# A change to a kernel

A Trainium2 kernel in Tile. Each change is traced through the code before it is run; then its result is given, and at the end why.

## The inputs

From the reference program:

~~~python
D_MODEL = 1024
BATCH = 1
SEQ = 1024
DEPTH = 1
D_MIX = D_MODEL
ATT_HEADS = 8
ATT_KV_HEADS = 2
ATT_HEAD_DIM = D_MIX // 16
ATT_WIDTH = ATT_HEADS * ATT_HEAD_DIM
ATT_KV_WIDTH = ATT_KV_HEADS * ATT_HEAD_DIM
WINDOW = 128
MLSTM_HEADS = 4
MLSTM_WIDTH = D_MIX - ATT_WIDTH
MLSTM_HEAD_DIM = MLSTM_WIDTH // MLSTM_HEADS
MLSTM_CHUNK = 64
QK_CONV_WIDTH = 4
IN_COLS = ATT_WIDTH + 2 * ATT_KV_WIDTH + 4 * MLSTM_WIDTH + 2 * MLSTM_HEADS
X_HEADS = 4
X_HEAD_DIM = D_MODEL // X_HEADS
MEM_LEN = 256
D_FF = 2816
FFN_CONV_WIDTH = 3
RMS_EPS = 1e-6
NEG_BIG = -1e30
kernel_name = 'hybrid_swa_mlstm_convffn_block'
_drawn_inputs = setup_inputs
def setup_inputs(seed: int = 0) -> dict:
    key = jax.random.key(seed)
    ks = jax.random.split(key, 22)
    f32 = jnp.float32
    def nrm(k, shape, scale):
        return jax.random.normal(k, shape, f32) * scale
    def gain(k, shape):
        return 1.0 + 0.02 * jax.random.normal(k, shape, f32)
    L = DEPTH
    f_bias = jnp.linspace(3.0, 6.0, MLSTM_HEADS, dtype=f32)
    return {
        'x': nrm(ks[0], (BATCH, SEQ, D_MODEL), 1.0),
        'mem': nrm(ks[1], (BATCH, MEM_LEN, D_MODEL), 1.0),
        'norm_mix_g': gain(ks[2], (L, D_MODEL)),
        'w_in': nrm(ks[3], (L, D_MODEL, IN_COLS), D_MODEL ** -0.5),
        'b_gate_if': jnp.concatenate(
            [nrm(ks[4], (L, MLSTM_HEADS), 0.1),
             f_bias[None] + nrm(ks[5], (L, MLSTM_HEADS), 0.1)], axis=-1),
        'conv_qk_w': nrm(ks[6], (L, QK_CONV_WIDTH, 2 * MLSTM_WIDTH), QK_CONV_WIDTH ** -0.5),
        'conv_qk_b': nrm(ks[7], (L, 2 * MLSTM_WIDTH), 0.02),
        'attn_sinks': nrm(ks[8], (L, ATT_HEADS), 0.5),
        'w_out': nrm(ks[9], (L, D_MIX, D_MODEL), D_MIX ** -0.5),
        'norm_xattn_g': gain(ks[10], (L, D_MODEL)),
        'norm_mem_g': gain(ks[11], (L, D_MODEL)),
        'wq_x': nrm(ks[12], (L, D_MODEL, X_HEADS * X_HEAD_DIM), D_MODEL ** -0.5),
        'wkv_x': nrm(ks[13], (L, D_MODEL, 2 * X_HEADS * X_HEAD_DIM), D_MODEL ** -0.5),
        'wo_x': nrm(ks[14], (L, X_HEADS * X_HEAD_DIM, D_MODEL), D_MODEL ** -0.5),
        'norm_ffn_g': gain(ks[15], (L, D_MODEL)),
        'w_up': nrm(ks[16], (L, D_MODEL, 2 * D_FF), D_MODEL ** -0.5),
        'conv_ffn_w': nrm(ks[17], (L, FFN_CONV_WIDTH, D_FF), FFN_CONV_WIDTH ** -0.5),
        'conv_ffn_b': nrm(ks[18], (L, D_FF), 0.02),
        'w_down': nrm(ks[19], (L, D_FF, D_MODEL), D_FF ** -0.5),
        'norm_final_g': gain(ks[20], (D_MODEL,)),
    }
def setup_inputs(seed=0):
    import zlib
    import numpy as np
    out = dict(_drawn_inputs(seed))
    spreads = {}
    factors = {'norm_mix_g': 7.131,
     'conv_qk_b': 42.356,
     'attn_sinks': 39.88,
     'norm_xattn_g': 8.0,
     'norm_mem_g': 8.0,
     'norm_ffn_g': 10.735,
     'conv_ffn_b': 30.078,
     'norm_final_g': 25.684}
    for name, (base, spread) in spreads.items():
        noise = np.random.default_rng([zlib.crc32(name.encode()), seed]).standard_normal(out[name].shape)
        drawn = base * np.exp(spread * noise) if base else spread * noise
        out[name] = jnp.asarray(drawn.astype(out[name].dtype))
    for name, factor in factors.items():
        out[name] = (out[name] * factor).astype(out[name].dtype)
    return out
~~~

## The kernel

This version passes the check below. Parts that the changes do not touch are left out, as marked.

~~~python
from contextlib import ExitStack
import concourse.bass as bass
import concourse.tile as tile
from concourse import mybir
from concourse.masks import make_identity
from concourse._compat import with_exitstack
F32 = mybir.dt.float32
F32R = mybir.dt.float32r
AF = mybir.ActivationFunctionType
ALU = mybir.AluOpType
AX = mybir.AxisListType
PSUM = bass.MemoryType.PSUM
DRAM = bass.MemoryType.DRAM
P = 128
S = 1024
D = 1024
KT = D // P
NB = S // P
HALF = 512
NM = 256
FF = 2816
NFF = FF // P
EPS = 1e-6
AH = 8
HD = 64
MH = 4
MD = 128
XH = 4
# ... lines 29 to 34 stand in the diff
    tc: tile.TileContext,
    x, mem, norm_mix_g, w_in, b_gate_if, conv_qk_w, conv_qk_b, attn_sinks,
    w_out, norm_xattn_g, norm_mem_g, wq_x, wkv_x, wo_x, norm_ffn_g, w_up,
# ... lines 38 to 44 stand in the diff
    scr = ctx.enter_context(tc.tile_pool(name="scr", bufs=1, space=DRAM))
    mm = ctx.enter_context(tc.tile_pool(name="mm", bufs=3, space=PSUM))
    sm = ctx.enter_context(tc.tile_pool(name="sm", bufs=5, space=PSUM))
    def slot(name, dt=F32, pool=None):
        return (pool or big).tile([P, SLOT], dt, tag="t", name=name)
    def full(name, dt=F32, pool=None):
        return slot(name, dt, pool)[:, :S]
    def ps_mm(name):
        return mm.tile([P, HALF], F32, tag="mm", name=name)
    def ps_sm(name):
        return sm.tile([P, HALF], F32, tag="sm", name=name)
    ident = const.tile([P, P], F32, name="ident")
    make_identity(nc, ident)
    ones = const.tile([P, P], F32, name="ones")
# ... lines 59 to 86 stand in the diff
        raw = wpool.tile([P, WSLOT], F32, tag="raw", name=f"raw{wi[0]}")
        hi = wpool.tile([P, WSLOT], F32R, tag="ws", name=f"whi{wi[0]}", bufs=6)
# ... lines 89 to 96 stand in the diff
        hi, lo = load_w([(lambda t: t.rearrange("p (k c) -> p k c", k=kn), src)], kn * n)
        return [t[:, :kn * n].rearrange("p (k c) -> p k c", k=kn) for t in (hi, lo)]
    def three(ps, whi, wlo, ahi, alo, first, last, wstat=True):
        if wstat:
            T.matmul(ps, lhsT=whi, rhs=ahi, start=first, stop=False)
            T.matmul(ps, lhsT=whi, rhs=alo, start=False, stop=False)
            T.matmul(ps, lhsT=wlo, rhs=ahi, start=False, stop=last)
        else:
# ... lines 105 to 111 stand in the diff
            nn = min(HALF, n - h0)
            ps = ps_mm(f"{name}_{h0}")
            ks = order or range(len(act))
            for k in ks:
# ... lines 116 to 121 stand in the diff
            A.copy(hi, ps)
            V.tensor_tensor(lo, ps, hi.bitcast(F32), op=ALU.subtract)
# ... lines 124 to 129 stand in the diff
        G.tensor_tensor(dst, dst, mhalf[:, 0:1].broadcast_to([P, n]) if n > NB else mhalf[:, :n], op=ALU.pow)
    x2d = x[0]
    xT_d = scr.tile([KT, P, S], F32, name="xT_d")
    x1_d = scr.tile([KT, P, S], F32, name="x1_d")
    gate_d = scr.tile([8, S], F32, name="gate_d")
    r1 = const.tile([P, NB], F32, name="r1")
    hT = [(full(f"hh{k}", F32R), full(f"hl{k}", F32R)) for k in range(KT)]
# ... lines 137 to 165 stand in the diff
            pr = ps_sm(f"p{name}{h0}")
            for i in range(4):
                dg = const.tile([P, P], F32, tag="dg", name=f"dg{name}{h0}_{i}", bufs=2)
                V.tensor_scalar(dg, ident, r[:, h0 * 4 + i:h0 * 4 + i + 1], None, op0=ALU.mult)
                T.matmul(pr[:, i * P:(i + 1) * P], lhsT=ones, rhs=dg, start=True, stop=True)
            V.tensor_copy(dst[:, h0 * HALF:(h0 + 1) * HALF], pr)
        return dst
    rbc = broadcast_r(r1, "rbc")
    win = w_in[0]
# ... lines 175 to 197 stand in the diff
        V.scalar_tensor_tensor(e, fg, -1.0, fg, op0=ALU.mult, op1=ALU.max)
        A.activation(e, e, AF.Exp, scale=-1.0)
        z = const.tile([P, NB, 4], F32, name="z")
        V.tensor_scalar(z, e, 2.0, None, op0=ALU.add)
        V.reciprocal(z, z)
        V.tensor_tensor(z, z, e, op=ALU.mult)
        z2 = const.tile([P, NB, 4], F32, name="z2")
        V.tensor_tensor(z2, z, z, op=ALU.mult)
# ... lines 206 to 209 left out
        V.scalar_tensor_tensor(pl, pl, 1.0, z, op0=ALU.add, op1=ALU.mult)
        V.tensor_scalar(fg, fg, 0.0, None, op0=ALU.min)
# ... lines 212 to 214 left out
        for dst, src in ((iT, lambda i: gat[:, i, 0:4]), (lfT, lambda i: fg[:, i, :])):
            for h0 in range(2):
                pg = ps_sm("pg")
# ... lines 218 to 221 left out
        V.tensor_tensor_scan(mrun, lfT, iT, 0.0, op0=ALU.add, op1=ALU.max)
# ... lines 223 to 226 left out
        V.tensor_tensor_scan(bcum, rst, lfT, 0.0, op0=ALU.mult, op1=ALU.add)
        gA = full("gA")[0:4, :]
        V.tensor_tensor(gA, bcum, mrun, op=ALU.subtract)
        G.dma_start(gate_d[0:4, :], gA)
        gB = full("gB")[0:4, :]
        V.tensor_tensor(gB, iT, bcum, op=ALU.subtract)
# ... lines 233 to 238 left out
        A.activation(gW, gW, AF.Exp)
        G.dma_start(gate_d[4:8, :], gW)
        A.activation(mrun, mrun, AF.Exp, scale=-1.0)
        tok = const.tile([P, 2, NB, 4], F32, name="tok")
        pg = ps_sm("pgt")
        for j, src in enumerate((gB, mrun)):
            for i in range(NB):
                o = j * 32 + i * 4
# ... lines 247 to 254 stand in the diff
                ci = s_ * 4 + h
                u = full(f"u{ci}")
                for ps, h0, nn in dense_T(w_cols(win, 768 + ci * P, P), hT, f"pmq{ci}"):
                    V.tensor_tensor(u[:, h0:h0 + nn], ps, rbc[:, h0:h0 + nn], op=ALU.mult)
                acc = full(f"acc{ci}")
                A.activation(acc, u, AF.Identity, scale=col(C_QK + 3 * 8 + ci), bias=col(B_QK + ci))
                for d in (1, 2, 3):
                    V.scalar_tensor_tensor(acc[:, d:], u[:, :S - d], col(C_QK + (3 - d) * 8 + ci), acc[:, d:],
                                           op0=ALU.mult, op1=ALU.add)
                A.activation(acc, acc, AF.Silu)
                qk.append(acc)
# ... lines 266 to 275 stand in the diff
                        sl = slice(i * P, (i + 1) * P)
                        for k in range(KT):
                            whi, wlo = parts[k // 4]
                            three(ps[:, 0:256], whi[:, k % 4, :], wlo[:, k % 4, :], hT[k][0][:, sl],
                                  hT[k][1][:, sl], k == 0, k == KT - 1, wstat=False)
                        for hh in (h, h + 1):
                            sp = ps[:, (hh - h) * P:(hh - h + 1) * P]
                            if which == 0:
# ... lines 284 to 290 left out
            W = abc.rearrange("p (c t) -> p c t", t=P)
# ... lines 292 to 299 left out
            for hf in range(2):
# ... lines 301 to 318 left out
                for ci in range(4):
                    c = hf * 4 + ci
                    sl = slice(c * P, (c + 1) * P)
                    cs = slice(ci * P, (ci + 1) * P)
# ... lines 323 to 335 left out
                        C = Cn
                    dn = ap.tile([P, 1], F32, tag="dn", name=f"dn{h}_{c}", bufs=4)
                    V.tensor_copy(dn, pn[:, 128:129])
                    V.scalar_tensor_tensor(dn, dn, -1.0, dn, op0=ALU.mult, op1=ALU.max)
                    V.tensor_tensor(dn, dn, tok[:, 1, c, h:h + 1], op=ALU.max)
                    V.reciprocal(dn, dn)
                    ho = ap.tile([P, P], F32, tag="ho", name=f"ho{h}_{c}", bufs=3)
# ... lines 343 to 351 stand in the diff
               allow_small_or_imprecise_dtypes=True)
        for h in range(AH):
            V.tensor_scalar(bias8[:, h, :], dist, -8.0 * 2.0 ** -(h + 1), None, op0=ALU.mult)
        G.affine_select(bias8, bias8, pattern=[[0, AH], [-1, 2 * P]], compare_op=ALU.is_ge,
                        fill=-8e30, base=P, channel_multiplier=1)
        G.affine_select(bias8, bias8, pattern=[[0, AH], [1, 2 * P]], compare_op=ALU.is_ge,
                        fill=-8e30, base=-1, channel_multiplier=-1)
        held, pos = None, [None]
        for j in range(4):
            srcq = [win[:, c:c + HD].rearrange("(k p) c -> p k c", p=P) for c in (HD * j, 256 + HD * j)]
# ... lines 362 to 371 stand in the diff
                lows = [0 if n else P for n in (n0, n0 + 1)]
                tag = f"{j}_{n0}"
                st = ap.tile([P, 24], F32, tag="st", name=f"st{tag}", bufs=4)
                mx, nm, sums, es, den, rd = [
                    st[:, 4 * q:4 * q + 4].rearrange("p (g b) -> p g b", g=2) for q in range(6)]
                sS = []
                for g in range(2):
                    gs = slice(g * HD, (g + 1) * HD)
                    pss = ps_sm(f"ps{tag}_{g}").rearrange("p (b c) -> p b c", b=2)
                    sg_ = ap.tile([P, HALF], F32, tag="w2", name=f"sS{tag}_{g}", bufs=8)
# ... lines 382 to 389 stand in the diff
                                               0.125, -1e30, ALU.add, ALU.max, mx[:, g, b_:b_ + 1])
                V.scalar_tensor_tensor(nm, mx, -1.0, nskj.unsqueeze(2).broadcast_to([P, 2, 2]),
                                       op0=ALU.mult, op1=ALU.min)
                V.tensor_tensor(es, nm, skj.unsqueeze(2).broadcast_to([P, 2, 2]), op=ALU.add)
                A.activation(es, es, AF.Exp)
                for g in range(2):
                    for b_ in range(2):
                        lo = lows[b_]
                        A.activation(sS[g][:, b_, lo:], sS[g][:, b_, lo:], AF.Exp, bias=nm[:, g, b_:b_ + 1],
                                     accum_out=sums[:, g, b_:b_ + 1])
# ... lines 400 to 402 left out
            def values(n0, got, j=j):
                lows, tag, rd, sS = got
                hf = n0 // 4
                if n0 % 4 == 0:
                    pos[0] = ps_sm(f"po{j}_{hf}")
                po = pos[0]
                for g in range(2):
                    gs = slice(g * HD, (g + 1) * HD)
                    pt = ps_sm(f"pt{tag}_{g}").rearrange("p (b k c) -> p b k c", b=2, k=2)
                    pT = ap.tile([P, HALF], F32, tag="w2", name=f"pT{tag}_{g}", bufs=8)
                    pT = pT.rearrange("p (b k c) -> p b k c", b=2, k=2)
                    for b_ in range(2):
                        lo = lows[b_]
# ... lines 416 to 419 left out
                    if lows[0]:
                        A.copy(pT[:, 0, 1, :], pt[:, 0, 1, :])
                        A.copy(pT[:, 1], pt[:, 1])
                    else:
                        A.copy(pT, pt)
                    for b_ in range(2):
                        n, k0 = n0 + b_, lows[b_] // P
                        for kc in range(k0, 2):
# ... lines 428 to 434 stand in the diff
                    held()
                held = lambda n0=n0, got=got, f=values: f(n0, got)
        held()
    ep = ctx.enter_context(tc.tile_pool(name="ep", bufs=6, reuse_waits="tile"))
    hm = [slot(f"hm{q}", F32R, ep)[:, :S].rearrange("p (k m) -> p k m", k=4) for q in range(4)]
    wkv = wkv_x[0]
    mn = []
    for i in range(2):
# ... lines 443 to 446 left out
        A.activation(sq, t, AF.Square, accum_out=rm)
        rstd_of(rm, rm)
        A.activation(t, t, AF.Copy, scale=rm)
        mn.append(t)
    for k in range(KT):
        pt = ps_sm(f"ptm{k}")
        for i in range(2):
# ... lines 454 to 464 stand in the diff
            sl = slice(h0, h0 + HALF)
            split_psum(src[:, sl], hi[:, sl], lo[:, sl], gain)
        return hi, lo
    def residual_in(dram, ct, name, pool=None):
        t = full(name, pool=pool)
        nc.sync.dma_start(t, dram[ct])
        return t
    def square_sum(acc, src, first):
        if first:
            A.activation(acc, src, AF.Square)
        else:
            t = full("sqt")
            w = src.shape[1]
            A.activation(t[:, :w], src, AF.Square)
            G.tensor_tensor(acc, acc, t[:, :w], op=ALU.add)
    def rstd_cols(acc, name):
        pr = ps_sm(f"pr_{name}")
        for i in range(NB):
            T.matmul(pr[:, i:i + 1], lhsT=acc[:, i * P:(i + 1) * P], rhs=ones[:, 0:1], start=True, stop=True)
        r = const.tile([P, NB], F32, name=f"r_{name}")
        V.tensor_copy(r, pr[:, 0:NB])
# ... lines 486 to 492 stand in the diff
    late = []
    for ct in range(KT):
        c0 = ct * P
        views = []
        for j in range(4):
            for s_, r0 in ((0, HD * j), (HD, 256 + HD * j)):
                views.append((lambda t, j=j, s_=s_: t[s_:s_ + HD, j * P:(j + 1) * P], wout[r0:r0 + HD, c0:c0 + P]))
# ... lines 500 to 503 left out
        x1 = residual_in(xT_d, ct, f"x1_{ct}")
        for ps, h0, nn in dense_T(w, cs_, f"py{ct}", order=order):
            sl = slice(h0, h0 + nn)
            V.tensor_tensor(x1[:, sl], ps, x1[:, sl], op=ALU.add)
            square_sum(sqx[:, sl], x1[:, sl], ct == 0)
        A.dma_start(x1_d[ct], x1)
        late.append((ct, x1))
# ... lines 511 to 521 stand in the diff
            split_psum(ps, kx[ct // 4][:, ct % 4, :], kx[2 + ct // 4][:, ct % 4, :])
    vx = [full(f"vx{q}", F32R) for q in range(4)]
    for hf in range(2):
        pss = [ps_mm(f"pvx{hf}_{m}") for m in range(2)]
        for kk in range(4):
            whi, wlo = w_cols(wkv, 1024 + hf * HALF, HALF, k0=2 * kk, kn=2)
            for m in range(2):
                for k in range(2):
                    kg = 2 * kk + k
                    three(pss[m], whi[:, k, :], wlo[:, k, :], hmk[kg][0][:, m * P:(m + 1) * P],
# ... lines 532 to 537 stand in the diff
        for h in range(XH):
            qx = []
            for s_ in range(2):
                ct = 2 * h + s_
                hi, lo = full(f"qxh{ct}", F32R), full(f"qxl{ct}", F32R)
# ... lines 543 to 549 stand in the diff
                st = xp.tile([P, 8], F32, tag="st", name=f"st{tag}", bufs=4)
                mx, nm, sums, rd = [st[:, 2 * q:2 * q + 2] for q in range(4)]
                sS = xp.tile([P, 2, NM], F32, tag="sS", name=f"sS{tag}", bufs=3)
                for ii in range(2):
                    sl = slice((i0 + ii) * P, (i0 + ii + 1) * P)
                    for s_ in range(2):
                        ct = 2 * h + s_
# ... lines 557 to 560 left out
                for ii in range(2):
                    A.activation(sS[:, ii, :], pss[:, ii, :], AF.Exp, bias=nm[:, ii:ii + 1],
                                 scale=rxs[:, i0 + ii:i0 + ii + 1], accum_out=sums[:, ii:ii + 1])
# ... lines 564 to 567 left out
            def values(i0, got, h=h, o2=o2):
                tag, sS = got
                hf = i0 // 4
# ... lines 571 to 573 left out
                pt = ps_sm(f"pt{tag}").rearrange("p (m i t) -> p m i t", m=2, i=2)
                for m in range(2):
                    for ii in range(2):
                        T.transpose(pt[:, m, ii, :], sS[:, ii, m * P:(m + 1) * P], ident)
                sl = slice((i0 % 4) * P, (i0 % 4 + 2) * P)
                split_psum(pt.rearrange("p m i t -> p m (i t)"), ath[:, :, sl], atl[:, :, sl])
                if i0 % 4 == 2:
                    for d in range(2):
                        po = ps_sm(f"pox{h}_{hf}_{d}")
# ... lines 583 to 589 stand in the diff
                    held()
# ... lines 591 to 597 stand in the diff
    for ct in range(KT):
        w = w_cols(wo_x[0], ct * P, P)
        xr = residual_in(x1_d, ct, f"x2_{ct}", ep if ct < 6 else None)
        for ps, h0, nn in dense_T(w, os_, f"pyx{ct}"):
            sl = slice(h0, h0 + nn)
            V.tensor_tensor(xr[:, sl], ps, xr[:, sl], op=ALU.add)
            square_sum(sqf[:, sl], xr[:, sl], ct == 0)
        x2.append(xr)
        late.append((ct, xr))
# ... lines 607 to 625 stand in the diff
            V.tensor_tensor(acc[:, sl], ps, acc[:, sl], op=ALU.mult)
            A.copy(hi[:, sl], acc[:, sl])
            V.tensor_tensor(lo[:, sl], acc[:, sl], hi[:, sl].bitcast(F32), op=ALU.subtract)
# ... lines 629 to 682 stand in the diff
        'norm_xattn_g', 'norm_mem_g', 'wq_x', 'wkv_x', 'wo_x', 'norm_ffn_g', 'w_up', 'conv_ffn_w',
        'conv_ffn_b', 'w_down', 'norm_final_g']
_OUTS = [((1, 1024, 1024), 'float32')]
def kernel(**inputs):
    import numpy as _np
    import concourse.bacc as _bacc
    import concourse.tile as _tile
# ... lines 690 to 693 left out
    for name in _INS:
        a = _np.ascontiguousarray(inputs[name])
        arrays[f"in_{name}_dram"] = a
        args.append(nc.dram_tensor(f"in_{name}_dram", a.shape, _mybir.dt.from_np(a.dtype), kind="ExternalInput").ap())
    for i, (shape, dtype) in enumerate(_OUTS):
        dt = _mybir.dt.from_np(_np.dtype(dtype))
        args.append(nc.dram_tensor(f"out_{i}_dram", shape, dt, kind="ExternalOutput").ap())
# ... lines 701 to 705 left out
~~~

## The check

Each version is built for the chip and then run in the instruction-level simulator with its race detector on. The run must end, and the outputs must be finite and agree with the reference within bounds. A version can fail by a data race, a semaphore race, a deadlock, NaN or inf, wrong values, a read of memory that it has not written, or a refusal by the build. The simulator fills memory that was never written with NaN and refuses most reads of bytes that still belong to an earlier tile. Tile gives a tile its slot at its first write; tiles of one tag take their slots in the order in which the code first writes them, while other ready work may be reordered; a deadlock over slots is found when the kernel is built.

## Change 1, to the kernel above

~~~diff
--- before.py
+++ after.py
@@ -29,6 +29,19 @@
 SLOT = 1032
 WSLOT = 1088
 FGROUPS = [4, 4, 4, 4, 4, 2]
+class Pinned:
+    on = False
+    def __init__(self, tc, eng):
+        self.tc, self.eng, self.last = tc, eng, None
+    def __getattr__(self, name):
+        f = getattr(self.eng, name)
+        def call(*a, **k):
+            ins = f(*a, **k)
+            if Pinned.on:
+                self.tc.keep_in_program_order(ins)
+                self.last = ins.ins
+            return ins
+        return call
 @with_exitstack
 def kernel_body(
     ctx: ExitStack,
@@ -38,7 +51,7 @@
     conv_ffn_w, conv_ffn_b, w_down, norm_final_g, out,
 ):
     nc = tc.nc
-    V, A, G, T = nc.vector, nc.scalar, nc.gpsimd, nc.tensor
+    V, A, G, T = [Pinned(tc, e) for e in (nc.vector, nc.scalar, nc.gpsimd, nc.tensor)]
     const = ctx.enter_context(tc.tile_pool(name="const", bufs=1))
     wpool = ctx.enter_context(tc.tile_pool(name="wpool", bufs=3))
     big = ctx.enter_context(tc.tile_pool(name="big", bufs=33, reuse_waits="tile"))
@@ -59,28 +72,40 @@
     V.memset(ones, 1.0)
     mhalf = const.tile([P, NB], F32, name="mhalf")
     V.memset(mhalf, -0.5)
-    rowsA = const.tile([72, P], F32, name="rowsA")
-    rowsB = const.tile([88, P], F32, name="rowsB")
-    for r0, src in ((0, norm_mix_g), (8, norm_xattn_g), (16, norm_mem_g), (24, norm_ffn_g)):
-        A.dma_start(rowsA[r0:r0 + 8, :], src.rearrange("o (k p) -> (o k) p", p=P))
-    A.dma_start(rowsA[32:64, :], conv_qk_w.rearrange("o t (k p) -> (o t k) p", p=P))
-    A.dma_start(rowsA[64:72, :], conv_qk_b.rearrange("o (k p) -> (o k) p", p=P))
-    A.dma_start(rowsB[0:66, :], conv_ffn_w.rearrange("o t (k p) -> (o t k) p", p=P))
-    A.dma_start(rowsB[66:88, :], conv_ffn_b.rearrange("o (k p) -> (o k) p", p=P))
+    warm = const.tile([P, 1], F32, name="warm")
+    A.activation(warm, ones[:, 0:1], AF.Square)
+    gmix = const.tile([8, P], F32, name="gmix")
+    A.dma_start(gmix, norm_mix_g.rearrange("o (k p) -> (o k) p", p=P))
     vec = const.tile([P, 160], F32, name="vec")
-    pv = ps_sm("pvec")
-    T.transpose(pv[:, 0:72], rowsA, ident[0:72, 0:72])
-    T.transpose(pv[:, 72:160], rowsB, ident[0:88, 0:88])
-    V.tensor_copy(vec, pv[:, 0:160])
+    pv = ps_sm("pvec0")
+    T.transpose(pv[:, 0:8], gmix, ident[0:8, 0:8])
+    V.tensor_copy(vec[:, 0:8], pv[:, 0:8])
     def col(i):
         return vec[:, i:i + 1]
     G_MIX, G_X, G_MEM, G_FFN, C_QK, B_QK, C_FF, B_FF = 0, 8, 16, 24, 32, 64, 72, 138
+    def small_vectors():
+        rowsA = const.tile([64, P], F32, name="rowsA")
+        rowsB = const.tile([88, P], F32, name="rowsB")
+        for r0, src in ((0, norm_xattn_g), (8, norm_mem_g), (16, norm_ffn_g)):
+            G.dma_start(rowsA[r0:r0 + 8, :], src.rearrange("o (k p) -> (o k) p", p=P))
+        G.dma_start(rowsA[24:56, :], conv_qk_w.rearrange("o t (k p) -> (o t k) p", p=P))
+        G.dma_start(rowsA[56:64, :], conv_qk_b.rearrange("o (k p) -> (o k) p", p=P))
+        G.dma_start(rowsB[0:66, :], conv_ffn_w.rearrange("o t (k p) -> (o t k) p", p=P))
+        G.dma_start(rowsB[66:88, :], conv_ffn_b.rearrange("o (k p) -> (o k) p", p=P))
+        G.dma_start(bgate, b_gate_if.partition_broadcast(P).rearrange("q o n -> q (o n)"))
+        G.dma_start(sink, attn_sinks.partition_broadcast(P).rearrange("q o n -> q (o n)"))
+        vec_rows.extend([rowsA, rowsB])
+    vec_rows = []
+    def vector_columns():
+        rowsA, rowsB = vec_rows
+        pv = ps_sm("pvec")
+        T.transpose(pv[:, 0:64], rowsA, ident[0:64, 0:64])
+        T.transpose(pv[:, 64:152], rowsB, ident[0:88, 0:88])
+        V.tensor_copy(vec[:, 8:160], pv[:, 0:152])
+        V.tensor_scalar(nsink, sink, -1.0, None, op0=ALU.mult)
     bgate = const.tile([P, 8], F32, name="bgate")
-    A.dma_start(bgate, b_gate_if.partition_broadcast(P).rearrange("q o n -> q (o n)"))
     sink = const.tile([P, 8], F32, name="sink")
-    A.dma_start(sink, attn_sinks.partition_broadcast(P).rearrange("q o n -> q (o n)"))
     nsink = const.tile([P, 8], F32, name="nsink")
-    V.tensor_scalar(nsink, sink, -1.0, None, op0=ALU.mult)
     wi = [0]
     def load_w(views, width):
         wi[0] += 1
@@ -89,8 +114,12 @@
         lo = wpool.tile([P, WSLOT], F32R, tag="ws", name=f"wlo{wi[0]}", bufs=6)
         for fn, src in views:
             nc.sync.dma_start(fn(raw[:, :width]), src)
-        A.copy(hi[:, :width], raw[:, :width])
-        G.tensor_tensor(lo[:, :width], raw[:, :width], hi[:, :width].bitcast(F32), op=ALU.subtract)
+        with ExitStack() as after:
+            if wi[0] <= 3:
+                for eng in (A, G):
+                    after.enter_context(tc.issue_after(eng.last))
+            A.copy(hi[:, :width], raw[:, :width])
+            G.tensor_tensor(lo[:, :width], raw[:, :width], hi[:, :width].bitcast(F32), op=ALU.subtract)
         return hi, lo
     def w_cols(w, c0, n, k0=0, kn=KT):
         src = w[k0 * P:(k0 + kn) * P, c0:c0 + n].rearrange("(k p) c -> p k c", p=P)
@@ -105,7 +134,7 @@
             T.matmul(ps, lhsT=ahi, rhs=whi, start=first, stop=False)
             T.matmul(ps, lhsT=ahi, rhs=wlo, start=False, stop=False)
             T.matmul(ps, lhsT=alo, rhs=whi, start=False, stop=last)
-    def dense_T(w, act, name, n=S, order=None):
+    def dense_T(w, act, name, n=S, order=None, mid=None):
         whi, wlo = w
         res = []
         for h0 in range(0, n, HALF):
@@ -116,6 +145,8 @@
                 three(ps[:, :nn], whi[:, k, :], wlo[:, k, :],
                       act[k][0][:, h0:h0 + nn], act[k][1][:, h0:h0 + nn], k == ks[0], k == ks[-1])
             res.append((ps[:, :nn], h0, nn))
+            if mid is not None and h0 == 0:
+                mid()
         return res
     def split_psum(ps, hi, lo, scale=None):
         if scale is None:
@@ -124,6 +155,11 @@
         else:
             A.activation(hi, ps, AF.Copy, scale=scale)
             V.scalar_tensor_tensor(lo, ps, scale, hi.bitcast(F32), op0=ALU.mult, op1=ALU.subtract)
+    def split_full(src, name):
+        hi, lo = full(name + "h", F32R), full(name + "l", F32R)
+        A.copy(hi, src)
+        V.tensor_tensor(lo, src, hi.bitcast(F32), op=ALU.subtract)
+        return hi, lo
     def rstd_of(dst, src):
         G.tensor_scalar(dst, src, 1.0 / D, EPS, op0=ALU.mult, op1=ALU.add)
         n = dst.shape[1]
@@ -137,29 +173,89 @@
     ssq = const.tile([P, NB], F32, name="ssq")
     xn = []
     for i in range(NB):
-        t = full(f"xn{i}")
-        nc.sync.dma_start(t, x2d[i * P:(i + 1) * P, :])
-        xn.append(t)
-    for hf in range(2):
+        xn.append(full(f"xn{i}"))
+    vraw = [full(f"vraw{kk}")[:, :784].rearrange("p (k c) -> p k c", k=2) for kk in range(4)]
+    def load_x(hf):
+        for i in range(hf * 4, hf * 4 + 4):
+            nc.sync.dma_start(xn[i], x2d[i * P:(i + 1) * P, :])
+    Pinned.on = True
+    load_x(0)
+    for kk in range(4):
+        rows = w_in[0][2 * kk * P:2 * (kk + 1) * P, :].rearrange("(k p) c -> p k c", p=P)
+        nc.sync.dma_start(vraw[kk][:, :, 0:256], rows[:, :, 1792:2048])
+        nc.sync.dma_start(vraw[kk][:, :, 256:384], rows[:, :, 640:768])
+        nc.sync.dma_start(vraw[kk][:, :, 384:392], rows[:, :, 2816:2824])
+    load_x(1)
+    small_vectors()
+    junk = full("junk")
+    xs = {}
+    def squares(hf):
+        for i in range(hf * 4, hf * 4 + 4):
+            A.activation(junk, xn[i], AF.Square, accum_out=ssq[:, i:i + 1])
+        hs = slice(hf * 4, hf * 4 + 4)
+        rstd_of(r1[:, hs], ssq[:, hs])
+    def transposed(hf, k):
         sl = slice(hf * HALF, (hf + 1) * HALF)
+        pt = ps_sm(f"ptx{hf}_{k}")
+        for i in range(4):
+            T.transpose(pt[:, i * P:(i + 1) * P], xn[hf * 4 + i][:, k * P:(k + 1) * P], ident)
+        hi, lo = hT[k][0][:, sl], hT[k][1][:, sl]
+        if k % 2 == 0:
+            t = wpool.tile([P, WSLOT], F32, tag="ws", name=f"xs{hf}_{k}", bufs=6)
+            xs[hf] = t[:, :S].rearrange("p (k t) -> p k t", k=2)
+        if k % 4 == 1:
+            xg = full(f"xg{hf}_{k}")[:, :HALF]
+            A.activation(xg, pt, AF.Copy, scale=col(G_MIX + k))
+            A.copy(hi, xg)
+            G.tensor_tensor(lo, xg, hi.bitcast(F32), op=ALU.subtract)
+        else:
+            split_psum(pt, hi, lo, col(G_MIX + k))
+        if k % 4 == 2:
+            A.copy(xs[hf][:, k % 2, :], pt)
+        else:
+            V.tensor_copy(xs[hf][:, k % 2, :], pt)
+        if k % 2:
+            nc.sync.dma_start(xT_d[k - 1:k + 1].rearrange("k p t -> p k t")[:, :, sl], xs[hf])
+    squares(0)
+    vparts = []
+    for k in range(KT):
+        transposed(0, k)
+        if k % 2:
+            n, raw = k // 2, vraw[k // 2]
+            hi, lo = [full(f"v{q}{n}", F32R)[:, :784].rearrange("p (k c) -> p k c", k=2) for q in ("hi", "lo")]
+            A.copy(hi, raw)
+            (V if n == 3 else G).tensor_tensor(lo, raw, hi.bitcast(F32), op=ALU.subtract)
+            vparts.append((hi, lo))
+    vs = full("vs").rearrange("p (i c) -> p i c", c=P)
+    gat = const.tile([P, NB, 8], F32, name="gat")
+    va = [None] * MH
+    sg = [None] * MH
+    def value_tile(h):
+        va[h] = slot(f"va{h}")[:, :NB * 129].rearrange("p (c d) -> p c d", c=NB)
+        V.memset(va[h][:, :, 128:129], 1.0)
+    for h in (0, 1):
+        value_tile(h)
+    def first_values(i):
+        ps = ps_mm(f"pvg{i}")
+        sl = slice(i * P, (i + 1) * P)
         for k in range(KT):
-            pt = (ps_mm if k % 2 else ps_sm)(f"ptx{hf}_{k}")
-            for i in range(4):
-                T.transpose(pt[:, i * P:(i + 1) * P], xn[hf * 4 + i][:, k * P:(k + 1) * P], ident)
-            hi, lo = hT[k][0][:, sl], hT[k][1][:, sl]
-            xs = full(f"xs{hf}_{k}")[:, :HALF]
-            if k % 2:
-                xg = full(f"xg{hf}_{k}")[:, :HALF]
-                A.activation(xg, pt, AF.Copy, scale=col(G_MIX + k))
-                A.copy(hi, xg)
-                G.tensor_tensor(lo, xg, hi.bitcast(F32), op=ALU.subtract)
-            else:
-                split_psum(pt, hi, lo, col(G_MIX + k))
-            V.tensor_copy(xs, pt)
-            nc.sync.dma_start(xT_d[k][:, sl], xs)
-    for i in range(NB):
-        A.activation(xn[i], xn[i], AF.Square, accum_out=ssq[:, i:i + 1])
-    rstd_of(r1, ssq)
+            whi, wlo = vparts[k // 2]
+            three(ps[:, 0:392], whi[:, k % 2, :], wlo[:, k % 2, :], hT[k][0][:, sl], hT[k][1][:, sl],
+                  k == 0, k == KT - 1, wstat=False)
+        for h in (0, 1):
+            A.activation(va[h][:, i, 0:128], ps[:, h * P:(h + 1) * P], AF.Copy, scale=r1[:, i:i + 1])
+        V.tensor_scalar(vs[:, i, :], ps[:, 256:384], r1[:, i:i + 1], None, op0=ALU.mult)
+        V.scalar_tensor_tensor(gat[:, i, :], ps[:, 384:392], r1[:, i:i + 1], bgate,
+                               op0=ALU.mult, op1=ALU.add)
+    squares(1)
+    for i in range(4):
+        first_values(i)
+        transposed(1, 2 * i)
+        transposed(1, 2 * i + 1)
+    vector_columns()
+    Pinned.on = False
+    for i in range(4, NB):
+        first_values(i)
     def broadcast_r(r, name):
         dst = full(name)
         for h0 in range(2):
@@ -175,23 +271,6 @@
     cat = [None] * KT
     with ExitStack() as actx:
         ap = actx.enter_context(tc.tile_pool(name="ap", bufs=1, reuse_waits="tile"))
-        vs = full("vs").rearrange("p (i c) -> p i c", c=P)
-        gat = const.tile([P, NB, 8], F32, name="gat")
-        srcv = win[:, 640:768].rearrange("(k p) c -> p k c", p=P)
-        srcg = win[:, 2816:2824].rearrange("(k p) c -> p k c", p=P)
-        vhi, vlo = load_w([(lambda t: t.rearrange("p (k c) -> p k c", k=KT)[:, :, 0:128], srcv),
-                           (lambda t: t.rearrange("p (k c) -> p k c", k=KT)[:, :, 128:136], srcg)], 8 * 136)
-        vhi = vhi.rearrange("p (k c) -> p k c", k=KT)
-        vlo = vlo.rearrange("p (k c) -> p k c", k=KT)
-        for i in range(NB):
-            ps = ps_mm(f"pvg{i}")
-            sl = slice(i * P, (i + 1) * P)
-            for k in range(KT):
-                three(ps[:, 0:136], vhi[:, k, :], vlo[:, k, :], hT[k][0][:, sl], hT[k][1][:, sl],
-                      k == 0, k == KT - 1, wstat=False)
-            A.activation(vs[:, i, :], ps[:, 0:128], AF.Copy, scale=r1[:, i:i + 1])
-            V.scalar_tensor_tensor(gat[:, i, :], ps[:, 128:136], r1[:, i:i + 1], bgate,
-                                   op0=ALU.mult, op1=ALU.add)
         fg = const.tile([P, NB, 4], F32, name="fg")
         V.tensor_copy(fg, gat[:, :, 4:8])
         e = const.tile([P, NB, 4], F32, name="e")
@@ -247,8 +326,6 @@
                 T.transpose(pg[:, o:o + 4], src[:, i * P:(i + 1) * P], ident[0:4, 0:4])
         V.tensor_copy(tok.rearrange("p j c h -> p (j c h)"), pg[:, 0:64])
         inv = MD ** -0.5
-        va = [None] * MH
-        sg = [None] * MH
         for h in range(MH):
             qk = []
             for s_ in range(2):
@@ -266,10 +343,12 @@
             q, k_ = qk
             if h % 2 == 0:
                 for hh in (h, h + 1):
-                    va[hh] = slot(f"va{hh}")[:, :NB * 129].rearrange("p (c d) -> p c d", c=NB)
-                    V.memset(va[hh][:, :, 128:129], 1.0)
+                    if va[hh] is None:
+                        value_tile(hh)
                     sg[hh] = full(f"sg{hh}").rearrange("p (c d) -> p c d", c=NB)
                 for which, base in ((0, 1792), (1, 2304)):
+                    if h == 0 and which == 0:
+                        continue
                     parts = [w_cols(win, base + h * P, 2 * P, k0=kk, kn=4) for kk in (0, 4)]
                     for i in range(NB):
                         ps = ps_mm(f"pvo{h}_{which}_{i}")
@@ -343,9 +422,18 @@
                     V.scalar_tensor_tensor(ho, pn[:, 0:128], dn, sg[h][:, c, :], op0=ALU.mult, op1=ALU.mult)
                     T.transpose(pht[:, cs], ho, ident)
                 A.copy(cat[4 + h][:, hf * HALF:(hf + 1) * HALF], pht)
-        kT = full("kT")
+        kh = [full(f"kh{g}", F32R) for g in range(2)]
+        kl = [full(f"kl{g}", F32R) for g in range(2)]
         for ps, h0, nn in dense_T(w_cols(win, 512, P), hT, "pk"):
-            V.tensor_tensor(kT[:, h0:h0 + nn], ps, rbc[:, h0:h0 + nn], op=ALU.mult)
+            sl = slice(h0, h0 + nn)
+            t = full(f"k32_{h0}")[:, :nn]
+            V.tensor_tensor(t, ps, rbc[:, sl], op=ALU.mult)
+            for g in range(2):
+                gs, os = slice(g * HD, (g + 1) * HD), slice((1 - g) * HD, (2 - g) * HD)
+                A.copy(kh[g][gs, sl], t[gs])
+                A.copy(kh[g][os, sl], t[gs])
+                V.tensor_tensor(kl[g][gs, sl], t[gs], kh[g][gs, sl].bitcast(F32), op=ALU.subtract)
+                V.tensor_tensor(kl[g][os, sl], t[gs], kh[g][gs, sl].bitcast(F32), op=ALU.subtract)
         bias8 = ap.tile([P, AH, 2 * P], F32, name="bias8")
         dist = full("dist")[:, :2 * P]
         G.iota(dist, pattern=[[-1, 2 * P]], base=P, channel_multiplier=1,
@@ -362,10 +450,21 @@
             wq = load_w([(lambda t: t.rearrange("p (k c) -> p k c", k=KT)[:, :, 0:HD], srcq[0]),
                          (lambda t: t.rearrange("p (k c) -> p k c", k=KT)[:, :, HD:P], srcq[1])], S)
             wq = [t[:, :S].rearrange("p (k c) -> p k c", k=KT) for t in wq]
-            qT = full(f"qT{j}")
+            qT = [full(f"qT{j}_{g}", F32R) for g in range(2)]
             for ps, h0, nn in dense_T(wq, hT, f"pq{j}"):
-                V.tensor_tensor(qT[:, h0:h0 + nn], ps, rbc[:, h0:h0 + nn], op=ALU.mult)
-            cat[j] = full(f"cat{j}")
+                sl = slice(h0, h0 + nn)
+                t = full(f"q32_{j}_{h0}")[:, :nn]
+                V.tensor_tensor(t, ps, rbc[:, sl], op=ALU.mult)
+                for g in range(2):
+                    gs, os = slice(g * HD, (g + 1) * HD), slice((1 - g) * HD, (2 - g) * HD)
+                    A.copy(qT[g][gs, sl], t[gs])
+                    V.tensor_tensor(qT[g][os, sl], t[gs], qT[g][gs, sl].bitcast(F32), op=ALU.subtract)
+            if j < 3:
+                cat[j] = full(f"cat{j}")
+            else:
+                for c in (4, 5, 6, 7, 0, 1):
+                    cat[c] = split_full(cat[c], f"c{c}")
+                cat[j] = full("c3h", F32R), full("c3l", F32R)
             skj = sink.rearrange("p (g j) -> p j g", g=2)[:, j, :]
             nskj = nsink.rearrange("p (g j) -> p j g", g=2)[:, j, :]
             def scores(n0, j=j, qT=qT, skj=skj, nskj=nskj):
@@ -382,8 +481,9 @@
                     sS.append(sg_.rearrange("p (b c) -> p b c", b=2))
                     for b_ in range(2):
                         n, lo = n0 + b_, lows[b_]
-                        T.matmul(pss[:, b_, lo:], lhsT=qT[gs, n * P:(n + 1) * P],
-                                 rhs=kT[gs, (n - 1) * P + lo:(n + 1) * P], start=True, stop=True)
+                        for kk in (kh, kl):
+                            T.matmul(pss[:, b_, lo:], lhsT=qT[g][:, n * P:(n + 1) * P],
+                                     rhs=kk[g][:, (n - 1) * P + lo:(n + 1) * P], start=kk is kh, stop=kk is kl)
                     for b_ in range(2):
                         lo = lows[b_]
                         V.tensor_tensor_reduce(sS[g][:, b_, lo:], pss[:, b_, lo:], bias8[:, j + 4 * g, lo:],
@@ -428,7 +528,13 @@
                             T.matmul(po[gs, (n % 4) * P:(n % 4 + 1) * P], lhsT=vs[:, n - 1 + kc, gs],
                                      rhs=pT[:, b_, kc, :], start=kc == k0, stop=kc == 1)
                 if n0 % 4 == 2:
-                    V.tensor_copy(cat[j][:, hf * HALF:(hf + 1) * HALF], po)
+                    sl = slice(hf * HALF, (hf + 1) * HALF)
+                    if j < 3:
+                        V.tensor_copy(cat[j][:, sl], po)
+                        if hf and j == 2:
+                            cat[j] = split_full(cat[j], f"c{j}")
+                    else:
+                        split_psum(po, cat[j][0][:, sl], cat[j][1][:, sl])
             for n0 in range(0, NB, 2):
                 got = scores(n0)
                 if held is not None:
@@ -454,11 +560,6 @@
             T.transpose(pt[:, i * P:(i + 1) * P], mn[i][:, k * P:(k + 1) * P], ident)
         split_psum(pt[:, 0:NM], hm[k // 4][:, k % 4, :], hm[2 + k // 4][:, k % 4, :], col(G_MEM + k))
     hmk = [(hm[k // 4][:, k % 4, :], hm[2 + k // 4][:, k % 4, :]) for k in range(KT)]
-    def split_full(src, name):
-        hi, lo = full(name + "h", F32R), full(name + "l", F32R)
-        A.copy(hi, src)
-        G.tensor_tensor(lo, src, hi.bitcast(F32), op=ALU.subtract)
-        return hi, lo
     def split_gain(src, name, gain):
         hi, lo = full(name + "h", F32R), full(name + "l", F32R)
         for h0 in range(0, S, HALF):
@@ -486,7 +587,7 @@
         rstd_of(r, r)
         return r
     order = (4, 5, 6, 7, 0, 1, 2, 3)
-    cs_ = {k: split_full(cat[k], f"c{k}") for k in order}
+    cs_ = {k: cat[k] if isinstance(cat[k], tuple) else split_full(cat[k], f"c{k}") for k in order}
     wout = w_out[0]
     sqx = full("sqx")
     hx = []
@@ -511,11 +612,6 @@
         if ct < 5 or ct == KT - 1:
             hx += [split_gain(t, f"hx{c}", col(G_X + c)) for c, t in late]
             late = []
-    rx = rstd_cols(sqx, "x")
-    rxs = const.tile([P, NB], F32, name="rxs")
-    V.tensor_scalar(rxs, rx, 1.0 / 16.0, None, op0=ALU.mult)
-    nrxs = const.tile([P, NB], F32, name="nrxs")
-    V.tensor_scalar(nrxs, rx, -1.0 / 16.0, None, op0=ALU.mult)
     kx = [full(f"kx{q}", F32R).rearrange("p (t m) -> p t m", t=4) for q in range(4)]
     for ct in range(KT):
         for ps, _, nn in dense_T(w_cols(wkv, ct * P, P), hmk, f"pkx{ct}", n=NM):
@@ -532,6 +628,11 @@
                           hmk[kg][1][:, m * P:(m + 1) * P], kg == 0, kg == KT - 1, wstat=False)
         for m in range(2):
             split_psum(pss[m], vx[m][:, hf * HALF:(hf + 1) * HALF], vx[2 + m][:, hf * HALF:(hf + 1) * HALF])
+    rx = rstd_cols(sqx, "x")
+    rxs = const.tile([P, NB], F32, name="rxs")
+    V.tensor_scalar(rxs, rx, 1.0 / 16.0, None, op0=ALU.mult)
+    nrxs = const.tile([P, NB], F32, name="nrxs")
+    V.tensor_scalar(nrxs, rx, -1.0 / 16.0, None, op0=ALU.mult)
     oT = []
     held, at = None, [None]
     with tc.tile_pool(name="xp", bufs=3, reuse_waits="tile") as xp:
@@ -543,7 +644,12 @@
                 for ps, h0, nn in dense_T(w_cols(wq_x[0], ct * P, P), hx, f"pqx{ct}"):
                     split_psum(ps, hi[:, h0:h0 + nn], lo[:, h0:h0 + nn])
                 qx.append((hi, lo))
-            o2 = [full(f"ox{h}_{d}", pool=ep if h < 3 else None) for d in range(2)]
+            if h < XH - 1:
+                o2 = [full(f"ox{h}_{d}", pool=ep) for d in range(2)]
+            else:
+                for c in range(4):
+                    oT[c] = split_full(oT[c], f"o{c}")
+                o2 = [(full(f"o{2 * h + d}h", F32R), full(f"o{2 * h + d}l", F32R)) for d in range(2)]
             def scores(i0, h=h, qx=qx):
                 tag = f"x{h}_{i0}"
                 pss = ps_sm(f"ps{tag}").rearrange("p (i m) -> p i m", i=2)
@@ -583,7 +689,14 @@
                         ds_ = slice((2 * h + d) * P, (2 * h + d + 1) * P)
                         for m in range(2):
                             three(po, vx[m][:, ds_], vx[2 + m][:, ds_], ath[:, m, :], atl[:, m, :], m == 0, m == 1)
-                        A.copy(o2[d][:, hf * HALF:(hf + 1) * HALF], po)
+                        sl = slice(hf * HALF, (hf + 1) * HALF)
+                        if h < XH - 1:
+                            A.copy(o2[d][:, sl], po)
+                        else:
+                            split_psum(po, o2[d][0][:, sl], o2[d][1][:, sl])
+                    if hf and h == XH - 2:
+                        for d in range(2):
+                            oT[2 * h + d] = split_full(oT[2 * h + d], f"o{2 * h + d}")
             for i0 in range(0, NB, 2):
                 got = scores(i0)
                 if held is not None:
@@ -591,7 +704,7 @@
                 held = lambda i0=i0, got=got, f=values: f(i0, got)
             oT += o2
         held()
-    os_ = [split_full(oT[k], f"o{k}") for k in range(KT)]
+    os_ = oT
     sqf = full("sqf")
     hf_ = []
     x2 = []
@@ -607,19 +720,32 @@
         if ct < 5 or ct == KT - 1:
             hf_ += [split_gain(t, f"hf{c}", col(G_FFN + c)) for c, t in late]
             late = []
-    rfb = broadcast_r(rstd_cols(sqf, "f"), "rfb")
+    rfb = []
+    def ffn_norm():
+        rfb.append(broadcast_r(rstd_cols(sqf, "f"), "rfb"))
+    def natural_residual():
+        res = []
+        for i in range(NB):
+            t = full(f"x2n{i}")
+            for c4 in range(2):
+                pt = ps_sm(f"ptn{i}_{c4}")
+                for c in range(4):
+                    T.transpose(pt[:, c * P:(c + 1) * P], x2[c4 * 4 + c][:, i * P:(i + 1) * P], ident)
+                A.copy(t[:, c4 * HALF:(c4 + 1) * HALF], pt)
+            res.append(t)
+        return res
     wup, wdn = w_up[0], w_down[0]
     def hidden(f):
         u = full(f"fu{f}")
-        for ps, h0, nn in dense_T(w_cols(wup, f * P, P), hf_, f"pg{f}"):
-            V.tensor_tensor(u[:, h0:h0 + nn], ps, rfb[:, h0:h0 + nn], op=ALU.mult)
+        for ps, h0, nn in dense_T(w_cols(wup, f * P, P), hf_, f"pg{f}", mid=None if f else ffn_norm):
+            V.tensor_tensor(u[:, h0:h0 + nn], ps, rfb[0][:, h0:h0 + nn], op=ALU.mult)
         acc = full(f"fa{f}")
         A.activation(acc, u, AF.Identity, scale=col(C_FF + 2 * NFF + f), bias=col(B_FF + f))
         for d in (1, 2):
             V.scalar_tensor_tensor(acc[:, d:], u[:, :S - d], col(C_FF + (2 - d) * NFF + f), acc[:, d:],
                                    op0=ALU.mult, op1=ALU.add)
         A.activation(acc, acc, AF.Silu)
-        G.tensor_tensor(acc, acc, rfb, op=ALU.mult)
+        G.tensor_tensor(acc, acc, rfb[0], op=ALU.mult)
         hi, lo = full(f"fh{f}", F32R), full(f"fl{f}", F32R)
         for ps, h0, nn in dense_T(w_cols(wup, FF + f * P, P), hf_, f"pu{f}"):
             sl = slice(h0, h0 + nn)
@@ -629,54 +755,43 @@
         return hi, lo
     f0 = 0
     pend = []
+    xr_ = None
     for gi, gn in enumerate(FGROUPS):
         while len(pend) < gn:
             pend.append(hidden(f0 + len(pend)))
+            if xr_ is None:
+                xr_ = natural_residual()
         cur = pend
         last = gi == len(FGROUPS) - 1
-        nxt = []
+        nxt = [] if last else [hidden(f0 + gn)]
+        def down_weights(h):
+            return [w_cols(wdn, h * HALF, HALF, k0=f0 + k, kn=2) for k in range(0, gn, 2)]
+        def down(i, h, ws):
+            ps = ps_mm(f"pd{gi}_{i}_{h}")
+            sl, cs = slice(i * P, (i + 1) * P), slice(h * HALF, (h + 1) * HALF)
+            for k in range(gn):
+                whi, wlo = ws[k // 2]
+                three(ps, whi[:, k % 2, :], wlo[:, k % 2, :], cur[k][0][:, sl], cur[k][1][:, sl],
+                      k == 0, k == gn - 1, wstat=False)
+            V.tensor_tensor(xr_[i][:, cs], ps, xr_[i][:, cs], op=ALU.add)
         if not last:
-            nxt.append(hidden(f0 + gn))
-        per = 8 // gn
-        if not last:
-            for cg in range(0, KT, per):
-                w = w_cols(wdn, cg * P, per * P, k0=f0, kn=gn)
-                for cc in range(per):
-                    ct = cg + cc
-                    for ps, h0, nn in dense_T([t[:, :, cc * P:(cc + 1) * P] for t in w], cur, f"pd{gi}_{ct}"):
-                        V.tensor_tensor(x2[ct][:, h0:h0 + nn], ps, x2[ct][:, h0:h0 + nn], op=ALU.add)
+            for h in range(2):
+                ws = down_weights(h)
+                for i in range(NB):
+                    down(i, h, ws)
         else:
             gfb = full("gfb")
             nc.sync.dma_start(gfb, norm_final_g.partition_broadcast(P))
-            sq3 = full("sq3")
-            ws = [w_cols(wdn, cg * P, per * P, k0=f0, kn=gn) for cg in range(0, KT, per)]
-            for hf in range(2):
-                sl = slice(hf * HALF, (hf + 1) * HALF)
-                for ct in range(KT):
-                    w = [t[:, :, (ct % per) * P:(ct % per + 1) * P] for t in ws[ct // per]]
-                    ps = ps_mm(f"pdl{hf}_{ct}")
-                    for k in range(gn):
-                        three(ps, w[0][:, k, :], w[1][:, k, :], cur[k][0][:, sl], cur[k][1][:, sl],
-                              k == 0, k == gn - 1)
-                    V.tensor_tensor(x2[ct][:, sl], ps, x2[ct][:, sl], op=ALU.add)
-                    square_sum(sq3[:, sl], x2[ct][:, sl], ct == 0)
-                pr = ps_sm(f"pr3_{hf}")
-                for i in range(4):
-                    t0 = hf * HALF + i * P
-                    T.matmul(pr[:, i:i + 1], lhsT=sq3[:, t0:t0 + P], rhs=ones[:, 0:1], start=True, stop=True)
-                r3 = const.tile([P, 4], F32, name=f"r3_{hf}")
-                V.tensor_copy(r3, pr[:, 0:4])
+            ws = [down_weights(h) for h in range(2)]
+            for i in range(NB):
+                for h in range(2):
+                    down(i, h, ws[h])
+                ot = full(f"ot{i}")
+                r3 = const.tile([P, 1], F32, name=f"r3_{i}", tag="r3", bufs=3)
+                A.activation(ot, xr_[i], AF.Square, accum_out=r3)
                 rstd_of(r3, r3)
-                for i in range(4):
-                    t0 = hf * HALF + i * P
-                    ot = full(f"ot{hf}_{i}")
-                    for c4 in range(2):
-                        pt = ps_sm(f"pto{hf}_{i}_{c4}")
-                        for c in range(4):
-                            T.transpose(pt[:, c * P:(c + 1) * P], x2[c4 * 4 + c][:, t0:t0 + P], ident)
-                        cs = slice(c4 * HALF, (c4 + 1) * HALF)
-                        V.scalar_tensor_tensor(ot[:, cs], pt, r3[:, i:i + 1], gfb[:, cs], op0=ALU.mult, op1=ALU.mult)
-                    nc.sync.dma_start(out[0][t0:t0 + P, :], ot)
+                V.scalar_tensor_tensor(ot, xr_[i], r3, gfb, op0=ALU.mult, op1=ALU.mult)
+                nc.sync.dma_start(out[0][i * P:(i + 1) * P, :], ot)
         f0 += gn
         pend = nxt
 _INS = ['x', 'mem', 'norm_mix_g', 'w_in', 'b_gate_if', 'conv_qk_w', 'conv_qk_b', 'attn_sinks', 'w_out',
~~~

### Trace

1. Hunks in order.
- `Pinned` wraps the engine objects and, while on, calls `tc.keep_in_program_order`.
- Setup: `gmix`, `warm`, `small_vectors`, `vector_columns`. `vec` is filled in two pieces, 0:8 and 8:160.
- `load_w`: `issue_after` edges for the first three weights.
- `dense_T` gains `mid`. `split_full` moves up and uses V.
- Start phase: `xn`, `vraw`, `junk`, `vhi`/`vlo`, `va`, `vs` in `big` (tag "t", 33 slots); `xs` in wpool tag "ws"; `first_values` on an mm bank, 392 columns.
- mLSTM: the value projection of heads 0 and 1 is skipped.
- Attention: `kh`, `kl`, `qT[g]` as F32R stacked over 128 partitions; cat tiles split early.
- Cross attention: `rx` is computed later; `oT` is split inside the loop.
- FFN: `ffn_norm` as `mid`; `natural_residual` makes eight `x2n` tiles; `down` produces token-major output; `r3` has tag bufs=3.

2. Vector columns. `rowsA` rows 0, 8, 16, 24:56, 56:64 land at vec columns 8, 16, 24, 32:64, 64:72; `rowsB` lands at 72:160. These equal G_X, G_MEM, G_FFN, C_QK, B_QK, C_FF, B_FF. `bgate` is written in `small_vectors()` before `first_values` reads it, and `nsink` is written in `vector_columns()` before attention.

3. Does `eng.last` exist when `load_w` first runs? The old first caller (vhi) is gone. The first call now comes in the head loop, after pinned A and G work has set `last`, so the attribute is set. The lines that would show how `keep_in_program_order` behaves are not printed, and the Trainium skill does not say.

4. Slots of `big` in the start phase, by first write: xn0-3 (4), vraw (8), xn4-7 (12), junk (13). After k=1: xn 8, vraw 3, junk 1, hT 4, v 2 = 18. After k=3: 23. After k=5: 28. At k=7: xn 8, junk 1, hT 16, vraw3 1, v 6 = 32. Does `vlo3` overflow? `vhi3` would be 33 and `vlo3` 34, but xn0-3 have their last readers in `transposed(0, 7)`, so four slots come back: 28, then 30, then 29 once vraw3 is done. va0 and va1 make 31, vs 32, xg1_1 33. It fits with nothing spare.

5. PSUM and shapes. `ps[:, 0:392]` is within 512 fp32. Heads 0 and 1 come from columns 1792:2048, vs from 640:768, gates from 2816:2824, matching the removed sources. `rstd_of(r1[:, hs], ...)` has n=4 and takes `mhalf[:, :4]`; r3 has n=1.

6. Stacked scores. `qT[g]` holds q_hi on `gs` and q_lo on `os`; `kh[g]` holds k_hi on both halves, `kl[g]` k_lo on both. The two matmuls give (q_hi+q_lo)(k_hi+k_lo). In `kl[g][os]` both inputs start on `gs`, one quadrant, which avoids the mismatched-quadrant hazard that the Trainium skill gives for VectorE. Two groups share a bank in `pss`: b_=0 is complete (`stop=kk is kl`) before b_=1 starts. A start clears the bits and not the data, as the PSUM page of the Trainium skill states, so the finished group survives.

7. Slots at j=3: hT 16, rbc 1, vs 1, kh/kl 4, cat 7, old qT 2 = 31. q32 makes 32, qT3_0 33, and qT3_1 takes a slot of qT2, whose scores precede it. After pq3, hT and rbc are free and the splits fit. Is cat[2] split too soon? The list is (4,5,6,7,0,1); cat[2] is split in `values(6)` of j=2, which runs as `held()` after `scores(0)` of j=3, following its last copy.

8. Cross attention. `oT` holds six entries when h=3 splits c 0..3. Entries 4 and 5 are split in the held `values(6)` of h=2. Entries 6 and 7 are tuples already. `os_` is all pairs.

9. FFN slots, `big` again. What is live as `hidden` runs? `hf_` is eight pairs from `split_gain`, each `full(...)`, so 16 tiles, read by every `hidden(f)` up to f=21. `rfb` is 1, read by every hidden. x2 has 6 tiles in `ep` and 2 in `big`.

10. `hidden(0)` ends with fh0 and fl0. Then `xr_ = natural_residual()` writes eight tiles with `t = full(f"x2n{i}")`. No pool is given, so they are in `big`. At that time: 16 + 1 + 2 (x2) + 2 + 8 = 29. The two x2 tiles are freed afterwards, giving 27. The x2n tiles live to the end, since `down` accumulates into `xr_` in every group.

11. The loop `while len(pend) < gn` with gn=4 goes on. Base: hf_ 16 + rfb 1 + x2n 8 = 25.
- hidden(1): pend 2, fu1 and fa1 give 29; after it, 25+4 = 29.
- hidden(2): fu2 30, fa2 31, fu2 freed 30, fh2 31, fl2 32, fa2 freed: 31.
- hidden(3): fu3 32, fa3 33, fu3 freed 32, fh3 33, then fl3 needs a 34th slot.

12. Can anything free a slot for fl3? fa3 is read by `V.tensor_tensor(lo[:, sl], acc[:, sl], hi[:, sl].bitcast(F32), ...)`, the write of fl3 itself. fh3 is read by that same instruction. fh0-2 and fl0-2 are read by `down` of group 0, whose chain over `range(gn)` needs fl3 too and which is coded after `hidden(f0 + gn)`. `hf_` and `rfb` wait for later hiddens, and x2n for later downs. Every holder waits on an instruction that comes after fl3. The six `ep` slots free after the transposes are of another pool and do not serve tag "t" of `big`.

13. Cross-check against the passing version: hf_ 16 + rfb 1 + x2 2 + pend 8 = 27; the next hidden adds fa, fh, fl = 30, under 33. So 33 was enough because six residual tiles sat in `ep`. The change moves the residual's whole 8 into `big`, and even past fl3 the extra `hidden(4)` would ask for 36.

14. Remaining tail: `gfb` and `ot` also use `big`, with only 2 pend pairs in the last group; r3 with 3 buffers closes. SBUF bytes grow by about 0.5 KiB in const (gmix); the total cannot be formed because some tile lines are left out.

15. Weighing. The start phase and attention trace through. The slot cycle at fl3 is independent of schedule, since tiles of one tag are first written in code order, and it is met when the kernel is built, before any value is computed. The forecast is a deadlock over slots of `big`.

Verdict before the run: it deadlocks (chance of passing: 4 in 100).

### Result

The version deadlocked.

~~~text
DeadlockException: Deadlock detected!
Tile fl3_7296 (needed by I-7355, InstTensorTensor from kernel.py::39) is waiting for a slot of tag 't' of pool 'big' (bufs=33); all of that tag's slots are held by fa3_7289, fh0_6804, fh1_7037, fh2_7166, fh3_7295, fl0_6805, fl1_7038, fl2_7167, hf0h_6187, hf0l_6188, hf1h_6259, hf1l_6260, hf2h_6331, hf2l_6332, hf3h_6403, hf3l_6404, hf4h_6475, hf4l_6476, hf5h_6679, hf5l_6680, hf6h_6685, hf6l_6686, hf7h_6691, hf7l_6692, rfb_6742, x2n0_6868, x2n1_6881, x2n2_6894, x2n3_6907, x2n4_6920, x2n5_6933, x2n6_6946, x2n7_6959.
Tile whi72_7613 (needed by I-7616, InstTensorCopy from kernel.py::39) is waiting for a slot of tag 'ws' of pool 'wpool' (bufs=6); all of that tag's slots are held by whi69_7427, whi70_7489, whi71_7495, wlo69_7428, wlo70_7490, wlo71_7496.
Tile raw75_7803 (needed by I-7806, InstDMACopy from kernel.py::116) is waiting for a slot of tag 'raw' of pool 'wpool' (bufs=3); all of that tag's slots are held by raw72_7612, raw73_7618, raw74_7737.
Tile pu4_512_7457 (needed by I-7458, InstMatmult from kernel.py::39) is waiting for a slot of tag 'mm' of pool 'mm' (bufs=3); all of that tag's slots are held by pg4_0_7366, pg4_512_7391, pu4_0_7432.
If the tiles on a line above must be live at the same time, raise bufs= for their tag or give some of them another tag.
  line 816, in kernel: with _tile.TileContext(nc) as tc:
~~~

## Trying a fix

Steps 10 to 13 found it: `fl3_7296` waits for tag 't' of `big` (bufs=33), held by 16 `hf_` tiles, `rfb_6742`, eight `x2n` tiles and eight of `pend` and `fa3`. The residual must gain no slots, so its blocks are transposed inside `x2`.

~~~diff
--- before.py
+++ after.py
@@ -725,14 +725,15 @@
         rfb.append(broadcast_r(rstd_cols(sqf, "f"), "rfb"))
     def natural_residual():
-        res = []
         for i in range(NB):
-            t = full(f"x2n{i}")
-            for c4 in range(2):
-                pt = ps_sm(f"ptn{i}_{c4}")
-                for c in range(4):
-                    T.transpose(pt[:, c * P:(c + 1) * P], x2[c4 * 4 + c][:, i * P:(i + 1) * P], ident)
-                A.copy(t[:, c4 * HALF:(c4 + 1) * HALF], pt)
-            res.append(t)
-        return res
+            for c in range(i, KT):
+                pt = ps_sm(f"ptn{i}_{c}")
+                si, sc = slice(i * P, (i + 1) * P), slice(c * P, (c + 1) * P)
+                T.transpose(pt[:, 0:P], x2[c][:, si], ident)
+                if c > i:
+                    T.transpose(pt[:, P:2 * P], x2[i][:, sc], ident)
+                A.copy(x2[i][:, sc], pt[:, 0:P])
+                if c > i:
+                    A.copy(x2[c][:, si], pt[:, P:2 * P])
+        return x2
     wup, wdn = w_up[0], w_down[0]
     def hidden(f):
~~~

The base in `big` becomes 16 + 1 + 2 = 19; four pending pairs make 27 and the next hidden's `fa`, `fh`, `fl` make 30, under 33. Each pair of blocks reaches PSUM before either is overwritten, and each off-diagonal pair is swapped once. New risk lies in ordering the in-place copies after the `split_gain` reads, which Tile tracks. SBUF does not grow. A fault in the tail or a wrong value, hidden until now, remains possible. Chance of passing: 84 in 100.

The patched version passed the check.

The run confirms that the slot cycle is gone and the values agree; the patched version was not run on a chip. The patch cures the fault. It gives up the separate `x2n` tiles: sixteen copies of 512 columns become 64 of 128, which in-place reuse orders. "must gain no slots" is too strict: the peak of 30 leaves room for three. `ep` could instead take some working tiles of later `hidden` calls.

## Why change 1 failed

The deciding rule is in the check's text: a tile takes its slot at its first write, tiles of one tag are first written in code order, and a cycle over slots stops the build. Before the change, the residual was accumulated in the `x2` tiles, six of which sit in pool `ep`, so only two of them took slots of `big` beside the pending pairs.

On a chip. The build stops while the instructions are being ordered, so no program exists and nothing reaches a chip.

The trace in hindsight. The forecast was right. Step 11 decided it: its count matches the message tile for tile. Step 12 rightly found that no holder can be released before `fl3` is written, but it does not give every last use: `fh3` is last read by `down` of group 0, and `fa3` by the second half's write of `fl3`.

Step 4 is false in "It fits with nothing spare" and "vs 32, xg1_1 33": junk's last use is in `squares(1)`, coded before `first_values(0)`, so the counts are vs 31 and xg1_1 32, one slot spare.

Step 3 left `keep_in_program_order` open, as its lines are not printed. The patched version keeps `Pinned` and `issue_after`, and its pass settles that doubt for the check. It likewise supports steps 6 to 8 on stacked scores and early splits. The "36" for `hidden(4)` in step 13 recounts as 25 + 8 + 3; no run reached that demand, as the patched version lowers the base from 25 to 19.

To carry over. When a change moves long-lived tiles into a tag of a pool shared with a loop's working tiles, add up that tag's slots at each first write where the demand may peak, tiles computed ahead for the next group included. Where the sum exceeds `bufs`, ask for each holder whether its last use can run without that write; if none can, the build deadlocks.
